# A change to a kernel

A Trainium2 kernel in Tile. Each change is traced through the code before it is run; then its result is given, and at the end why.

## The inputs

From the reference program:

~~~python
D_MODEL = 1024
BATCH = 1
SEQ = 512
DEPTH = 1
HEAD_DIM = 64
MIX_WIDTH = D_MODEL
NSA_WIDTH = MIX_WIDTH // 2
DSA_WIDTH = MIX_WIDTH - NSA_WIDTH
NSA_HEADS = NSA_WIDTH // HEAD_DIM
NSA_KV_HEADS = 2
NSA_KV_W = NSA_KV_HEADS * HEAD_DIM
DSA_HEADS = DSA_WIDTH // HEAD_DIM
DSA_KV_HEADS = 2
DSA_KV_W = DSA_KV_HEADS * HEAD_DIM
IDX_HEADS = 4
IDX_DIM = 64
CMP_BLOCK = 32
CMP_STRIDE = 16
CMP_HIDDEN = 256
SEL_BLOCK = 64
SEL_TOPN = 16
WINDOW = 512
DSA_TOPK_MAX = 256
ROPE_THETA = 10000.0
EPS = 1e-6
Q_BLOCK = 128
SEL_Q_BLOCK = 64
NEG = -1e30
FORCE = 1e6
ATTN_SCALE = HEAD_DIM ** -0.5
IN_WIDTHS = (NSA_WIDTH, NSA_KV_W, NSA_KV_W, NSA_KV_W, NSA_KV_W, NSA_KV_W, NSA_KV_W,
             3 * NSA_HEADS, NSA_WIDTH,
             DSA_WIDTH, DSA_KV_W, DSA_KV_W, IDX_HEADS * IDX_DIM, IDX_DIM, IDX_HEADS, DSA_WIDTH)
IN_COLS = sum(IN_WIDTHS)
DEPTH_2 = 2
LRU_WIDTH = D_MODEL
LRU_BLOCKS = 8
LRU_BLOCK_W = LRU_WIDTH // LRU_BLOCKS
CONV_W = 4
LRU_C = 8.0
MLA_HEADS = 8
def setup_inputs(seed=0):
    out = dict(first_inputs(seed))
    for name, value in second_inputs(seed + 1).items():
        if name != "x":
            out[name + "_2"] = value
    return out
def setup_inputs(seed=0):
    import zlib
    import numpy as np
    out = dict(_drawn_inputs(seed))
    spreads = {}
    factors = {'norm_gain': 8.0,
     'nsa_q_gain': 8.0,
     'nsa_kc_gain': 31.504,
     'nsa_ks_gain': 8.0,
     'nsa_kw_gain': 8.0,
     'cmp_pe_k': 8.0,
     'cmp_k_b1': 29.639,
     'cmp_pe_v': 12.041,
     'cmp_v_b1': 64.0,
     'dsa_q_gain': 8.0,
     'dsa_k_gain': 8.0,
     'conv_b_2': 200.0,
     'lru_ba_2': 200.0,
     'lru_bx_2': 200.0,
     'q_norm_g_2': 64.0,
     'kv_norm_g_2': 64.0,
     'final_norm_g_2': 143.72,
     'b_ada_2': 7.228,
     'conv_w_2': 7.153,
     'lru_wa_2': 64.0,
     'lru_wx_2': 22.332,
     'lru_a_param_2': 64.0,
     'w_ffn_in_2': 8.0,
     'w_ffn_out_2': 8.0}
    for name, (base, spread) in spreads.items():
        noise = np.random.default_rng([zlib.crc32(name.encode()), seed]).standard_normal(out[name].shape)
        drawn = base * np.exp(spread * noise) if base else spread * noise
        out[name] = __import__('jax').numpy.asarray(drawn.astype(out[name].dtype))
    for name, factor in factors.items():
        out[name] = (out[name] * factor).astype(out[name].dtype)
    return out
~~~

## The kernel

This version passes the check below. Parts that the changes do not touch are left out, as marked.

~~~python
from contextlib import ExitStack
import concourse.bass as bass
import concourse.tile as tile
from concourse import mybir
from concourse._compat import with_exitstack
F32 = mybir.dt.float32
F32R = mybir.dt.float32r
BF16 = mybir.dt.bfloat16
I32 = mybir.dt.int32
AF = mybir.ActivationFunctionType
ALU = mybir.AluOpType
AX = mybir.AxisListType
S = 512
NT = 4
D = 1024
KD = 8
NEG = -1e30
# ... lines 18 to 20 left out
KF = FF // 128
SEGS = [(0, 8), (8, 8), (16, 6)]
L2 = 2
VW = 67
MH = 8
FB = 10
AB = 2
# ... lines 28 to 33 left out
PI_HALF = 1.5707963267948966
# ... lines 35 to 38 left out
def hybrid_kernel(ctx: ExitStack, tc: tile.TileContext, a: dict, out: bass.AP):
    nc = tc.nc
    PSUM = bass.MemoryType.PSUM
    const = ctx.enter_context(tc.tile_pool(name="const", bufs=1))
    wpool = ctx.enter_context(tc.tile_pool(name="wpool", bufs=1))
    psp = ctx.enter_context(tc.tile_pool(name="psp", bufs=1, space=PSUM))
    NB = {"mm": 2, "s": 3, "pt": 2, "o": 1}
    class HP:
        def __init__(self, pool, counts):
            self.pool, self.counts = pool, counts
        def tile(self, shape, dt, tag, name, bufs=None):
            return self.pool.tile(shape, dt, tag=tag, name=name, bufs=bufs or self.counts[tag])
    pS = HP(ctx.enter_context(tc.tile_pool(name="pS", bufs=1)), {"sq": 2})
    def bank(tag):
        return psp.tile([128, 512], F32, tag=tag, name=tag, bufs=NB[tag])
    uid = [0]
    def name(s):
        uid[0] += 1
        return f"{s}{uid[0]}"
    def act(o, i, f=AF.Copy, **kw):
        nc.scalar.activation(o, i, f, **kw)
    def tt(o, x, y, op, e=None):
        (e or nc.vector).tensor_tensor(o, x, y, op)
    def sub_l(o, x, h):
        nc.vector.tensor_tensor(o, x, h.bitcast(F32), ALU.subtract)
    def split_s(h, l, x, s_):
        act(h, x, scale=s_)
        nc.vector.scalar_tensor_tensor(l, x, s_, h.bitcast(F32), ALU.mult, ALU.subtract)
    def split(h, l, x):
        act(h, x)
        sub_l(l, x, h)
    eng = {"wl": nc.vector}
    def wsplit(src, n, keep=False):
        raw = wpool.tile([128, 1024], F32, tag="raw", name=name("raw"), bufs=3)
        h = wpool.tile([128, 1024], F32R, tag="wh", name=name("wh"), bufs=3)
        l = wpool.tile([128, 1024], F32R, tag="wl", name=name("wl"), bufs=3)
        with tc.high_priority(offset=600):
            nc.sync.dma_start(raw[:, :n], src)
            act(h[:, :n], raw[:, :n])
            tt(l[:, :n], raw[:, :n], h[:, :n].bitcast(F32), ALU.subtract, eng["wl"])
        return (h, l, raw) if keep else (h, l)
    def urgent():
        return tc.high_priority(offset=100000)
    def wraw(src, n):
        raw = wpool.tile([128, 1024], F32, tag="raw", name=name("raw"), bufs=3)
        nc.sync.dma_start(raw[:, :n], src)
        return raw
    def drain(gen):
        for _ in gen:
            pass
# ... lines 89 to 91 left out
    def mm(o, l, r, start, stop):
        nc.tensor.matmul(o, l, r, start=start, stop=stop)
    ident = const.tile([128, 128], F32, name="ident")
    ident_b = const.tile([128, 128], BF16, name="ident_b")
# ... lines 96 to 98 left out
    small = const
    pwr = const.tile([128, 32], F32, name="pwr")
    nc.vector.memset(pwr, 0.5)
    act(pwr, pwr, scale=-1.0)
# ... lines 103 to 105 left out
    class Norm:
        def __init__(self):
            self.n = 0
        def add(self, x_kt):
            if self.n == 0:
                sq = self.acc = pX.tile([128, S], F32, name="sa")
            else:
                sq = pS.tile([128, S], F32, "sq", name("sq"))
            act(sq, x_kt, AF.Square)
            if self.n:
                tt(self.acc, self.acc, sq, ALU.add)
            self.n += 1
    def proj_T(hs, wh, wl, ps, c0=0, k0=0, k1=None, width=128, kstride=128, n=None):
        n = n or len(hs)
        first = last = True
        for k in range(k0, n if k1 is None else k1):
            h, l = hs[k]
            o = k * kstride + c0
            ah, al = wh[:, o:o + width], wl[:, o:o + width]
            mm(ps, ah, h, first and k == 0, False)
            mm(ps, ah, l, False, False)
            mm(ps, al, h, False, last and k == n - 1)
# ... lines 128 to 142 left out
    def proj_T_steps(hs, wh, wl, ps):
        for k in range(len(hs)):
            proj_T(hs, wh, wl, ps, k0=k, k1=k + 1)
            yield
# ... lines 147 to 151 left out
    mods, parts = [], [const.tile([128, 48, 2], F32, name="part")] * 2
    for l in range(L2):
        mods.append(const.tile([128, 48], F32, name=f"mod{l}"))
# ... lines 155 to 157 left out
                w = wpool.tile([128, 512], F32, tag="ada", name=name("ada"), bufs=AB)
# ... lines 159 to 165 left out
    DV, GP = nc.vector, nc.gpsimd
    procs = []
    def go(gen):
        p = [gen, 0]
        procs.append(p)
        step(p)
        return p
# ... lines 173 to 178 left out
        for _ in range(n):
# ... lines 180 to 184 left out
    def pe(ns):
        clock[0] += ns
        while clock[0] >= TICK:
            clock[0] -= TICK
            tick()
    def finish(p):
        while p in procs:
            step(p)
    plan = []
    loaded, ready, count = {}, {}, [0, 0, 0]
    def load_chunk():
        i = count[0]
        if i < len(plan):
            key, l, o, n, _ = plan[i]
            raw = wpool.tile([128, 1024], F32, tag="raw", name=name("raw"), bufs=3)
            nc.sync.dma_start(raw[:, :n], (a[key] if l is None else a[key][l])[:, o:o + n])
            loaded[i] = raw
            count[0] += 1
    def split_chunk(i):
        n, e = plan[i][3:]
        raw = loaded.pop(i)
# ... lines 206 to 208 left out
        h = wpool.tile([128, 1024], F32R, tag="wh", name=name("wh"), bufs=3)
        lo = wpool.tile([128, 1024], F32R, tag="wl", name=name("wl"), bufs=3)
# ... lines 211 to 213 left out
        if ahead[0] == 1 and e is GP:
            for c in (0, 512):
                p_ = slice(c, min(c + 512, n))
# ... lines 217 to 220 left out
    splitting = []
    ahead = [2]
    def run_ahead(i):
        yield 1
        while count[1] <= min(i + ahead[0], len(plan) - 1):
            k = count[1]
            count[1] += 1
            yield from split_chunk(k)
        if count[0] <= i + 3:
            load_chunk()
    def take(key, l, o, n):
# ... lines 232 to 238 left out
        while count[1] <= i:
            count[1] += 1
            finish(go(split_chunk(count[1] - 1)))
        splitting.append(go(run_ahead(i)))
        count[2] += 1
        return ready.pop(i)
    def later(n, gen):
        yield n
        yield from gen
    def w_dense(hs, w, ps, k0=0, k1=None, n=KD, need=None):
        for k in range(k0, n if k1 is None else k1):
            if need:
                need(k)
            proj_T(hs, w[0], w[1], ps, k0=k, k1=k + 1, n=n)
            tick()
    b1 = ctx.enter_context(ExitStack())
    pB = b1.enter_context(tc.tile_pool(name="pB", bufs=1, reuse_waits="tile"))
# ... lines 256 to 262 stand in the diff
    KAh = pB.tile([128, 6, S], F32R, name="KAh")
    KAl = pB.tile([128, 6, S], F32R, name="KAl")
    VA = pB.tile([128, NT, 3, 2, 2, 64], F32R, name="VA")
    rbx = pB.tile([128, S], F32, name="rbx")
    ngain = const.tile([128, 8], F32, name="ngain")
    rsx = pP.tile([128, NT], F32, name="rsx")
    CG = pP.tile([128, 5, NT, 64], F32, name="CG")
    SG = pP.tile([128, 5, NT, 64], F32, name="SG")
    def load_x():
        xs = []
        for hf in range(2):
            z_ = B.tile([128, 4, S], F32, "Z", name("x0"))
            for k in range(4):
                kt = hf * 4 + k
                nc.sync.dma_start(z_[:, k, :], a["xT"][:, kt * S:(kt + 1) * S])
                xs.append(z_[:, k, :])
                yield xs
    W1 = a["w1"]
    off = {}
    o_ = 0
    for nm_, w_ in (("E", 348), ("C", 384), ("A", 512), ("Dv", 384), ("kv", 256), ("Bq", 512), ("z", 1024)):
        off[nm_] = o_
        o_ += w_ * 8
    WD = {"E": 348, "C": 384, "A": 512, "Dv": 384, "Bq": 512}
    def plan1(o, n, e=None):
        plan.append(("w1", None, o, n, e or DV))
    def plan_n(key, cw=None, es=(DV, GP, DV, GP)):
        C = WD[key]
        for c in range(4):
            plan1(off[key] + c * 2 * C, 2 * C, es[c])
            if cw is not None:
                plan.append(("cw1", cw, c * 1024, 1024, None))
    plan_n("E")
    plan1(off["kv"], 1024, GP)
    plan_n("C", 0)
    plan1(off["kv"] + 1024, 1024, GP)
    plan_n("A", 1, (GP, GP, GP, GP))
    plan_n("Bq", None, (GP, GP, GP, GP))
# ... lines 301 to 306 stand in the diff
    load_chunk()
    next(xs0)
    next(xs0)
    load_chunk()
    next(xs0)
    next(xs0)
    load_chunk()
    for _ in xs0:
        pass
    nc.sync.dma_start(ident, a["cst"][:, 0:128])
# ... lines 317 to 328 left out
    cmpmask = cst[:, 0:128].rearrange("p (t c) -> p t c", t=NT)
    valid = cst[:, 128:132]
# ... lines 331 to 337 left out
    hs = []
    sax = P.tile([128, S], F32, "cp", name("sax"))
    def x_parts(k):
        h = H.tile([128, S], F32R, "H", name("hh"))
        l_ = H.tile([128, S], F32R, "H", name("hl"))
# ... lines 343 to 345 left out
    def x_square(k):
# ... lines 347 to 349 left out
        sq = P.tile([128, S], F32, "cp", name("sq"))
# ... lines 351 to 376 left out
    gates = pB.tile([128, NT, 24], F32, name="gates")
    wis = pB.tile([128, NT, 4], F32, name="wis")
    def dense_N(key, before=None, beside=None):
        C = WD[key]
# ... lines 381 to 387 left out
        for c in range(4):
# ... lines 389 to 391 left out
            for t in range(NT):
                ts = slice(t * 128, (t + 1) * 128)
# ... lines 394 to 414 left out
        ps = bank("pt")
        ts = slice(t * 128, (t + 1) * 128)
# ... lines 417 to 419 left out
        def fin():
            yield
            src = ps[:, :n * 128].rearrange("p (k q) -> p k q", k=n)
            halves = [(slice(e * 64, e * 64 + 64), slice(64 - e * 64, 128 - e * 64), dst[:, e:2 * n:2, ts])
                      for e in range(2)]
            for m, o_, d in halves:
                act(d[m], src[m])
            for m, o_, d in halves:
                sub_l(d[o_], src[m], d[m])
        go(fin())
    def to_k(dh, dl, R, t, n):
        ps = bank("pt")
        ts = slice(t * 128, (t + 1) * 128)
# ... lines 433 to 435 left out
        def fin():
            yield
            src = ps[:, :n * 128].rearrange("p (k q) -> p k q", k=n)
            act(dh[:, :, ts], src)
            sub_l(dl[:, :, ts], src, dh[:, :, ts])
        go(fin())
    QIK = H.tile([128, 8, S], F32R, "Q", name("QIK"))
    QN = H.tile([128, 8, S], F32R, "Q", name("QN"))
    KIh, KIl = QIK[:, 4, :], QIK[:, 5, :]
    QI = [QIK[:, h, :] for h in range(4)]
# ... lines 446 to 484 left out
                    r_ = pS.tile([128, 512], F32, "sq", name("rel"))
# ... lines 486 to 491 left out
    masks = {}
# ... lines 493 to 508 left out
    KK = [(KAh[:, h, :], KAl[:, h, :]) for h in range(6)]
# ... lines 510 to 565 left out
    VV = [VA[:, :, h // 2, h % 2] for h in range(6)]
# ... lines 567 to 573 left out
    KCh = pB.tile([128, 2, 32], F32R, name="KCh")
    KCl = pB.tile([128, 2, 32], F32R, name="KCl")
    VC = pB.tile([32, 2, 2, 64], F32R, name="VC")
# ... lines 577 to 582 left out
        ps = bank("s")
# ... lines 584 to 598 left out
        box = []
# ... lines 600 to 613 left out
    def cmp_end(s, ps):
# ... lines 615 to 624 left out
        if s == 0:
            k3 = kc[:31, 0:128].rearrange("p (g d) -> p g d", g=2)
            sq = kc[:31, 128:256].rearrange("p (g d) -> p g d", g=2)
# ... lines 628 to 641 left out
            tp = bank("pt")
# ... lines 643 to 653 left out
    ahead[0] = 1
# ... lines 655 to 678 left out
    ahead[0] = 2
    go(settled(cE, post_E))
    k0 = kv_tile(0)
    cC = dense_N("C", beside=cmp_step(0, k0))
    go(settled(cC, post_C))
    k1 = kv_tile(1)
    cA = dense_N("A", beside=cmp_step(1, k1))
    go(settled(cA, lambda c_: post_q(c_, 0, 0, QN)))
    cB = dense_N("Bq")
    QD = H.tile([128, 8, S], F32R, "Q", name("QD"))
    go(settled(cB, lambda c_: post_q(c_, 4, 1, QD)))
    go(settled(dense_N("Dv"), post_V))
    zt = [B.tile([128, 4, S], F32, "Z", name("z")) for _ in range(2)]
    def z_out(n, r, ps):
        yield
        z_ = zt[n][:, r, :]
        tt(z_, ps, rbx, ALU.mult)
        yield
        act(z_, z_, AF.Silu)
    for r in range(4):
        w = take("w1", None, off["z"] + r * 1024, 1024)
        ps = bank("mm")
        w_dense(hs, w, ps)
        go(z_out(0, r, ps))
# ... lines 703 to 890 stand in the diff
    isres = pp.tile([128, S], F32, name="isres")
# ... lines 892 to 897 stand in the diff
        u = rp.tile([128, 40], F32, name=name("spt"))
        ap_ = v
# ... lines 900 to 909 stand in the diff
        nc.vector.tensor_scalar(e, ap_, -1.0, 0.0, ALU.mult, ALU.max)
# ... lines 911 to 919 stand in the diff
        posr = rp.tile([128, S], I32, name="posr")
        nc.sync.dma_start(posr, bass.AP(tensor=a["posr"].tensor, offset=a["posr"].offset, ap=[[0, 128], [1, S]]))
        invf = rp.tile([128, 32], F32, name="invf")
        nc.sync.dma_start(invf, a["invf"])
# ... lines 924 to 932 stand in the diff
        kk = rp.tile([128, NT, 32], F32, name="kk")
        tt(ang, posf[:, :, None].to_broadcast([128, NT, 32]), invf[:, None, :].to_broadcast([128, NT, 32]), ALU.mult)
        nc.vector.tensor_scalar(kk, ang, INV_2PI, MAGIC, ALU.mult, ALU.add)
        nc.vector.tensor_scalar(kk, kk, MAGIC, None, ALU.subtract)
# ... lines 937 to 1033 stand in the diff
        new()
        yield
        sq = pS.tile([128, S], F32, "sq", name("sq"))
        if m == 0:
            st["acc"] = sq = Lp.tile([128, S], F32, "F", name("sa"))
        act(sq, x[m], AF.Square)
        if gain is not None:
            h, l_ = (Lp.tile([128, S], F32R, "R", name("xg")) for _ in range(2))
            act(h, x[m], scale=gain[:, m:m + 1])
            st["xg"].append((h, l_))
        yield
        if m:
            tt(st["acc"], st["acc"], sq, ALU.add)
        if gain is not None:
            nc.vector.scalar_tensor_tensor(l_, x[m], gain[:, m:m + 1], h.bitcast(F32), ALU.mult, ALU.subtract)
    def rms(acc):
# ... lines 1050 to 1061 left out
    def enter(st, gain, shift, weights):
        hs, first, box = [], [], {"n": 0}
# ... lines 1064 to 1102 left out
        xg = st["xg"]
# ... lines 1104 to 1117 left out
        ahead[0] = 2
# ... lines 1119 to 1135 left out
        hs, first, need = enter(st, sc1, mod, [w_in(0), w_in(1)])
        gw = {}
        def small_w(key, hf):
            raw = wpool.tile([128, 512], F32, tag="ada", name=name("gw"), bufs=AB)
# ... lines 1140 to 1160 left out
            sq = pS.tile([128, S], F32, "sq", name("sq"))
# ... lines 1162 to 1218 left out
            def fin():
                yield
                res = []
                for ps, b0 in pair_:
                    r_ = Lp.tile([128, S], F32, "F", name("ri"))
                    act(r_, ps, AF.Sigmoid, bias=vec[:, b0 + m:b0 + m + 1])
                    res.append(r_)
                ris[m] = res
                yield
                tt(res[1], res[1], xc, ALU.mult, nc.gpsimd)
# ... lines 1229 to 1231 left out
            def fin(ps):
                ga = gas[m] = Lp.tile([128, S], F32, "F", name("ga"))
                yield
                act(ga, ps, AF.Sigmoid)
            w_tile(8 + m, fin)
        def gate_b(m, beside=None):
            def fin(ps):
                g_ = gb[m] = Lp.tile([128, S], F32, "G", name("gb"))
                raw_gb.append(g_)
                yield
                act(g_, ps)
# ... lines 1243 to 1253 left out
                sq = sqs[m] = pS.tile([128, S], F32, "sq", name("a2"))
# ... lines 1255 to 1296 left out
            def fin():
                yield
                if g is None:
                    act(h, ps)
                    yield 2
                    sub_l(l_, ps, h)
                else:
                    act(h, ps, AF.Identity, scale=g)
                    yield 2
                    nc.vector.scalar_tensor_tensor(l_, ps, g, h.bitcast(F32), ALU.mult, ALU.subtract)
# ... lines 1307 to 1314 left out
        st = {"xg": [], "last": []}
        for p_ in range(4):
# ... lines 1317 to 1345 left out
        for _ in att:
            pass
        hs, first, need = enter(st, sc1[:, 8:16], mod[:, 24:32], [("ffi", l, k * 1024, 1024) for k in range(2)])
        if l == 0:
            pa = go(later(24, ada_steps(1, 0, 48, 4)))
        st = {"xg": [], "last": []}
        nxt = None
        for c0, n in SEGS:
# ... lines 1354 to 1401 left out
        pend = []
        def use():
            w, j, hf = pend.pop(0)
            nc.vector.scalar_tensor_tensor(w, w, 1.0, c_bc[:, hf * 512:(hf + 1) * 512], ALU.mult, ALU.mult,
                                           accum_out=parts[l][:, j, hf:hf + 1])
# ... lines 1407 to 1409 left out
                    w = wpool.tile([128, 512], F32, tag="ada", name=name("ada"), bufs=AB)
# ... lines 1411 to 1420 left out
        for hf in range(2):
# ... lines 1422 to 1425 left out
        wh, wl, _ = take("uqr", l, 0, 1024)
# ... lines 1427 to 1432 left out
            tmp = pS.tile([128, S], F32, "sq", name("rt"))
# ... lines 1434 to 1452 left out
    def mla(l, cq, ckv, kph, kpl, qr, gb, ys, sig_b, st, sc1, scale_f):
        hw, VS, QR, QK, PT, PS, due = {}, {}, {}, {}, {}, {}, {}
# ... lines 1455 to 1464 left out
            def fin():
                yield
                vh = Lp.tile([128, S], F32R, "R", name("vh"))
                vl = Lp.tile([128, S], F32R, "R", name("vl"))
                act(vh, ps)
                yield
                sub_l(vl, ps, vh)
                VS[hp].append((vh, vl))
# ... lines 1473 to 1527 left out
                sm = small.tile([128, 4], F32, tag="st", name=name("st"), bufs=12)
# ... lines 1529 to 1538 left out
        def turn2(hd, t):
# ... lines 1540 to 1550 left out
            def fin():
                src = tp[:, :(t + 1) * 128].rearrange("p (k q) -> p k q", q=128)
                act(h[:, :t + 1, ts], src)
                yield
                sub_l(l_[:, :t + 1, ts], src, h[:, :t + 1, ts])
            pe(107 * (t + 1))
            go(fin())
        def pv_head(hd):
# ... lines 1559 to 1569 left out
            def fin():
                last = hd == MH - 1
# ... lines 1572 to 1589 left out
        ahead[0] = 1
        yy = {}
        def wo2(m):
# ... lines 1593 to 1595 left out
        for i in range(n):
            hd, k = divmod(i, 4)
            last = hd + 1 == MH
# ... lines 1599 to 1621 left out
        w_dense(yy, w0, p0, 4, 5)
        turn2(*seq[n - 1])
        w_dense(yy, w0, p0, 5, 6)
        w1 = wo2(1)
        p1 = bank("mm")
        w_dense(yy, w1, p1, 0, 2)
        pv_head(MH - 1)
        w_dense(yy, w1, p1, 2, 7)
        w_dense(yy, w0, p0, 6)
        for m in range(KD):
            if m == 1:
                w_dense(yy, w1, p1, 7)
            elif m:
                p0 = bank("mm")
                w_dense(yy, wo2(m), p0)
# ... lines 1637 to 1643 stand in the diff
        finish(p)
    for rb in rms(st["acc"]):
        pass
    for kt in range(KD):
        o_ = Lp.tile([128, S], F32, "F", name("fo"))
        nc.vector.scalar_tensor_tensor(o_, x[kt], fgain[:, kt:kt + 1], rb, ALU.mult, ALU.mult)
        nc.sync.dma_start(out[kt * 128:(kt + 1) * 128, :], o_)
def _pack(w, cols, kt0=0, kt1=None):
    K = w.shape[0] // 128
    w = w.reshape(K, 128, w.shape[1])[kt0:kt1]
    w = w[:, :, cols]
    return w.transpose(1, 0, 2).reshape(128, -1)
def _layout(inp):
# ... lines 1657 to 1662 left out
    ident = np.eye(128, dtype=f)
    mask = np.where(ar(128)[None, :] <= ar(128)[:, None], f(0), f(NEG)).astype(f)
    inv1 = np.power(10000.0, -(ar(32, dtype=np.float64) / 32)).astype(f)
    def tab(pos):
        ang = (pos.astype(f)[:, None] * inv1[None, :]).astype(f).astype(np.float64)
# ... lines 1668 to 1688 left out
    E = np.concatenate([ar(2584, 2840), ar(2840, 2904), ar(2904, 2908), ar(1280, 1304)])
    C = np.concatenate([ar(768, 896), ar(1024, 1152), ar(2328, 2456)])
    Dv = np.concatenate([ar(896, 1024), ar(1152, 1280), ar(2456, 2584)])
    perm = [np.concatenate([ar(64) + (gg * 4 + r) * 64 for gg in range(2)]) for r in range(4)]
    parts = [_pack(w, E), _pack(w, C), _pack(w, ar(512)), _pack(w, Dv),
# ... lines 1694 to 1717 left out
    w2, vec, lwa, lwx, uqr, uqk, wo2, ffi, ffo = ([] for _ in range(9))
    for l in range(L2):
        w = g["w_in_2"][l]
        p_ = [_pack(w, ar(1024, 1472))]
# ... lines 1722 to 1724 left out
        vec.append(np.concatenate([_vec(cw[j]) for j in range(4)] + [
            _vec(g["conv_b_2"][l]), g["lru_ba_2"][l].T, g["lru_bx_2"][l].T, _vec(g["lru_a_param_2"][l]),
            _vec(g["q_norm_g_2"][l]), _vec(g["kv_norm_g_2"][l])], 1))
# ... lines 1728 to 1766 left out
~~~

## The check

Each version is built for the chip and then run in the instruction-level simulator with its race detector on. The run must end, and the outputs must be finite and agree with the reference within bounds. A version can fail by a data race, a semaphore race, a deadlock, NaN or inf, wrong values, a read of memory that it has not written, or a refusal by the build. The simulator fills memory that was never written with NaN and refuses most reads of bytes that still belong to an earlier tile. Tile gives a tile its slot at its first write; tiles of one tag take their slots in the order in which the code first writes them, while other ready work may be reordered; a deadlock over slots is found when the kernel is built.

## Change 1, to the kernel above

~~~diff
--- before.py
+++ after.py
@@ -256,7 +256,7 @@
     pH = b1.enter_context(tc.tile_pool(name="pH", bufs=1, reuse_waits="tile"))
     prep_ctx = ExitStack()
     pP = prep_ctx.enter_context(tc.tile_pool(name="pP", bufs=1, reuse_waits="tile", side="right"))
-    prep_ctx.enter_context(tc.manual_schedule())
+    ctx.enter_context(tc.manual_schedule())
     B = HP(pB, {"Z": 2})
     H = HP(pH, {"H": 16, "Q": 2})
     P = HP(pP, {"R": 3, "cp": 4})
@@ -301,6 +301,39 @@
     plan_n("Dv", None, (GP, GP, GP, GP))
     for r in range(4):
         plan1(off["z"] + r * 1024, 1024, (GP, GP, GP, GP)[r])
+    for r in range(4):
+        plan1(off["z"] + (4 + r) * 1024, 1024, GP)
+    for m in range(KD):
+        plan.append(("wo1", None, m * 1024, 1024, GP if m < 3 else DV))
+    GB = ((0, 1), (2, 3), (4,), (6, 7))
+    EP, EG = 3, 5
+    def chunks(key, l, o, n, count=1, e=None):
+        plan.extend((key, l, o + k * n, n, e or DV) for k in range(count))
+    for l in range(L2):
+        def w2_(k, e=None):
+            chunks("w2", l, 3584 + k * 1024, 1024, 1, e)
+        w2_(0), w2_(1)
+        for k in range(4):
+            chunks("w2", l, k * 896, 896, 1, DV if k % 2 else GP)
+        for p_ in range(4):
+            if p_:
+                w2_(2 * p_, GP), w2_(2 * p_ + 1, GP)
+            if p_ == 2:
+                chunks("uqr", l, 0, 1024, 1)
+            if p_ == EP:
+                w2_(16 + EG)
+            for k in range(2):
+                w2_(8 + 2 * p_ + k, DV if p_ == 2 else GP)
+            for m in GB[p_]:
+                if m == KD - 1:
+                    chunks("uqk", l, 0, 1024)
+                w2_(16 + m)
+        chunks("uqk", l, 1024, 1024, 3, GP)
+        chunks("wo2", l, 0, 1024, 3, GP)
+        chunks("wo2", l, 3072, 1024, 5)
+        for c0, n in SEGS:
+            chunks("ffi", l, 2 * c0 * 1024, 1024, 2 * n)
+            chunks("ffo", l, c0 * 1024, n * 128, KD)
     xs0 = load_x()
     x0 = next(xs0)
     nc.sync.dma_start(ngain, a["ngain"])
@@ -703,188 +736,224 @@
     while procs:
         tick()
     prep_ctx.close()
-    def z_proj(n):
-        for r in range(4):
-            wh, wl = wsplit(W1[:, off["z"] + (n * 4 + r) * 1024:off["z"] + (n * 4 + r + 1) * 1024], 1024)
-            ps = bank("mm")
-            yield from proj_T_steps(hs, wh, wl, ps)
-            tt(zt[n][:, r, :], ps, rbx, ALU.mult)
-            act(zt[n][:, r, :], zt[n][:, r, :], AF.Silu)
     pC = ctx.enter_context(tc.tile_pool(name="pC", bufs=1, reuse_waits="tile", side="right"))
     c_bc = pC.tile([128, D], F32, name="c_bc")
     nc.sync.dma_start(c_bc, bass.AP(tensor=a["c"].tensor, offset=a["c"].offset, ap=[[0, 128], [1, D]]))
     for l in range(L2):
         nc.sync.dma_start(mods[l], a["bada"][l])
     att_ctx = ExitStack()
-    A = HP(att_ctx.enter_context(tc.tile_pool(name="pA", bufs=1, side="right", reuse_waits="tile")), {"p": 10, "pth": 3, "ptl": 3, "pc": 1})
-    def head_softmax(q, kh, kl, t, coef, mask):
+    A = HP(att_ctx.enter_context(tc.tile_pool(name="pA", bufs=1, side="right", reuse_waits="tile")),
+           {"p": 10, "pth": 3, "ptl": 3, "pc": 1, "st": 5})
+    TS = (3, 0, 2, 1)
+    units = [(br, t, g) for t in TS for g in range(2) for br in range(2)] + [(2, t, g) for t in TS for g in range(2)]
+    probs, stats, due, pcs = {}, {}, {}, {}
+    def score(u, r):
+        br, t, g = u
+        hd = g * 4 + r
+        kh, kl = KK[br * 2 + g]
+        q = (QD if br == 2 else QN)[:, hd, t * 128:(t + 1) * 128]
         W = 128 * (t + 1)
         N = max(W, 256)
         ps = bank("s")
-        mm(ps[:, :N], q[:, t * 128:(t + 1) * 128], kh[:, :N], True, False)
-        mm(ps[:, :N], q[:, t * 128:(t + 1) * 128], kl[:, :N], False, False)
-        if mask is None:
+        mm(ps[:, :N], q, kh[:, :N], True, False)
+        mm(ps[:, :N], q, kl[:, :N], False, False)
+        if br == 2 and t:
+            mm(ps[:, :W], ident_b, masks[t], False, True)
+        else:
             mm(ps[:, t * 128:W], ident_b, mask_b, False, True)
-        else:
-            mm(ps[:, :W], ident_b, mask, False, True)
-        st = small.tile([128, 4], F32, tag="st", name=name("st"), bufs=12)
-        nc.vector.tensor_reduce(st[:, 1:2], ps[:, :W], AX.X, ALU.max, negate=True)
-        p = A.tile([128, 512], F32, "p", name("p"))
-        act(p[:, :W], ps[:, :W], AF.Exp, bias=st[:, 1:2], accum_out=st[:, 2:3])
-        nc.vector.reciprocal(st[:, 3:4], st[:, 2:3])
-        if coef is None:
-            nc.gpsimd.tensor_scalar(p[:, :W], p[:, :W], st[:, 3:4], 0.0, ALU.mult, ALU.add)
-        else:
-            nc.gpsimd.tensor_scalar(p[:, :W], p[:, :W], st[:, 3:4], coef, ALU.mult, ALU.mult)
-        return p
-    def split_pt(tp, n=128):
-        ph = A.tile([128, S], F32R, "pth", name("pth"))
-        pl = A.tile([128, S], F32R, "ptl", name("ptl"))
-        act(ph[:n], tp[:n])
-        sub_l(pl[:n], tp[:n], ph[:n])
-        return ph, pl
-    def turn(ps_list, kb):
+        if r == 0:
+            probs[u], due[u] = [], []
+            stats[u] = A.tile([128, 12], F32, "st", name("st"))
+        st = stats[u]
+        def fin():
+            yield
+            nc.vector.tensor_reduce(st[:, r:r + 1], ps[:, :W], AX.X, ALU.max, negate=True)
+            yield
+            p = A.tile([128, 512], F32, "p", name("p"))
+            act(p[:, :W], ps[:, :W], AF.Exp, bias=st[:, r:r + 1], accum_out=st[:, 4 + r:5 + r])
+            probs[u].append(p)
+            if r < 3:
+                return
+            yield
+            nc.vector.reciprocal(st[:, 8:12], st[:, 4:8])
+            for k in range(4):
+                p = probs[u][k][:, :W]
+                if br == 2:
+                    nc.gpsimd.tensor_scalar(p, p, st[:, 8 + k:9 + k], 0.0, ALU.mult, ALU.add)
+                else:
+                    c = (g * 4 + k) * 3 + br + 1
+                    nc.gpsimd.tensor_scalar(p, p, st[:, 8 + k:9 + k], gates[:, t, c:c + 1], ALU.mult, ALU.mult)
+        due[u].append(go(fin()))
+        pe(2 * N / 2.4 + (W if br == 2 else 128) / 2.4)
+    def cmp_probs(t):
+        ps = bank("s")
+        for h in range(8):
+            q_ = QN[:, h, t * 128:(t + 1) * 128]
+            mm(ps[:, h * 32:(h + 1) * 32], q_, KCh[:, h // 4, :], True, False)
+            mm(ps[:, h * 32:(h + 1) * 32], q_, KCl[:, h // 4, :], False, True)
+        stt = small.tile([128, 24], F32, tag="stc", name=name("stc"), bufs=2)
+        def fin():
+            yield 2
+            pc = pcs[t] = A.tile([128, 256], F32, "pc", name("pc"))
+            p3 = pc.rearrange("p (h c) -> p h c", h=8)
+            tt(p3, ps[:, :256].rearrange("p (h c) -> p h c", h=8), cmpmask[:, t, None, :].to_broadcast([128, 8, 32]), ALU.add)
+            nc.vector.tensor_reduce(stt[:, 0:8], p3, AX.X, ALU.max)
+            yield
+            tt(p3, p3, stt[:, 0:8, None].to_broadcast([128, 8, 32]), ALU.subtract, nc.gpsimd)
+            yield 2
+            act(pc, pc, AF.Exp)
+            yield
+            nc.vector.tensor_reduce(stt[:, 8:16], p3, AX.X, ALU.add)
+            nc.vector.reciprocal(stt[:, 16:24], stt[:, 8:16])
+            nc.vector.scalar_tensor_tensor(stt[:, 16:24], gates[:, t, 0::3], valid[:, t:t + 1], stt[:, 16:24], ALU.mult, ALU.mult)
+            yield
+            tt(p3, p3, stt[:, 16:24, None].to_broadcast([128, 8, 32]), ALU.mult, nc.gpsimd)
+        due["c", t] = [go(fin())]
+        pe(16 * 53)
+    def turned(srcs, n=128):
         tp = bank("pt")
         for r in range(4):
-            nc.tensor.transpose(tp[:, r * 128:(r + 1) * 128], ps_list[r][:, kb * 128:(kb + 1) * 128], ident)
-        return split_pt(tp)
-    def cmp_turn(t, g):
-        tp = bank("pt")
-        for r in range(4):
-            nc.tensor.transpose(tp[:32, r * 128:(r + 1) * 128], pcs[t][:, (g * 4 + r) * 32:(g * 4 + r + 1) * 32], ident)
-        return split_pt(tp, 32)
-    def pv(o, V, ph, pl, start, stop):
+            nc.tensor.transpose(tp[:n, r * 128:(r + 1) * 128], srcs[r], ident)
+        box = []
+        def fin():
+            yield
+            ph = A.tile([128, S], F32R, "pth", name("pth"))
+            act(ph[:n], tp[:n])
+            yield
+            pl = A.tile([128, S], F32R, "ptl", name("ptl"))
+            sub_l(pl[:n], tp[:n], ph[:n])
+            box.extend((ph[:n], pl[:n]))
+        p = go(fin())
+        pe(4 * 107)
+        return p, box
+    outs = {}
+    parts1 = []
+    def pv(p, box, V, key, start, end):
+        finish(p)
+        if start:
+            outs[key] = bank(("o", "o")[len(parts1) % 2])
+            parts1.append(key)
+        o = outs[key]
         v = V.rearrange("p a d -> p (a d)")
-        n = v.shape[0]
-        mm(o, v, ph[:n], start, False)
-        mm(o, v, pl[:n], False, stop)
-    mix = []
+        mm(o, v, box[0], start, False)
+        mm(o, v, box[1], False, end)
+        if end:
+            ends[key] = go(out_tile(o, *key))
+        pe(427)
+    ends = {}
+    MX = []
     def out_tile(o, g, t, br):
         z = zt[br]
         m, s_ = (slice(0, 64), slice(64, 128)) if g == 0 else (slice(64, 128), slice(0, 64))
+        last = br and t == TS[-1] and g
+        yield
         c = pS.tile([128, S], F32, "sq", name("oc"))
         act(c[m], o[s_])
+        yield
         tt(c[m], o[m], c[m], ALU.add)
         zz = z[m, :, t * 128:(t + 1) * 128]
-        tt(zz, zz, c[m].rearrange("p (r q) -> p r q", r=4), ALU.mult, None if br and t == TS[-1] else nc.gpsimd)
+        tt(zz, zz, c[m].rearrange("p (r q) -> p r q", r=4), ALU.mult, None if last else nc.gpsimd)
         if br and g:
-            mix_part(t)
-    pcs = {}
-    def cmp_probs(t):
-        ps = bank("s")
-        for h in range(8):
-            g = h // 4
-            q_ = QN[:, h, t * 128:(t + 1) * 128]
-            mm(ps[:, h * 32:(h + 1) * 32], q_, KCh[:, g, :], True, False)
-            mm(ps[:, h * 32:(h + 1) * 32], q_, KCl[:, g, :], False, True)
-        pc = A.tile([128, 256], F32, "pc", name("pc"))
-        p3 = pc.rearrange("p (h c) -> p h c", h=8)
-        stt = small.tile([128, 24], F32, tag="stc", name=name("stc"), bufs=2)
-        tt(p3, ps[:, :256].rearrange("p (h c) -> p h c", h=8), cmpmask[:, t, None, :].to_broadcast([128, 8, 32]), ALU.add)
-        nc.vector.tensor_reduce(stt[:, 0:8], p3, AX.X, ALU.max)
-        tt(p3, p3, stt[:, 0:8, None].to_broadcast([128, 8, 32]), ALU.subtract)
-        act(pc, pc, AF.Exp)
-        nc.vector.tensor_reduce(stt[:, 8:16], p3, AX.X, ALU.add)
-        nc.vector.reciprocal(stt[:, 16:24], stt[:, 8:16])
-        nc.vector.scalar_tensor_tensor(stt[:, 16:24], gates[:, t, 0::3], valid[:, t:t + 1], stt[:, 16:24], ALU.mult, ALU.mult)
-        tt(p3, p3, stt[:, 16:24, None].to_broadcast([128, 8, 32]), ALU.mult)
-        pcs[t] = pc
-    TS = (3, 0, 2, 1)
-    units = [(br, t, g) for t in TS for g in range(2) for br in range(2)] + [(2, t, g) for t in TS for g in range(2)]
-    probs = {}
-    LEAD, LAG = 2, 2
-    def s_step(u, r):
+            if not MX:
+                MX.append(H.tile([128, 8, S], F32R, "Q", name("MX")))
+            yield 1 if last else 3
+            ts = slice(t * 128, (t + 1) * 128)
+            act(MX[0][:, 0:4, ts], z[:, :, ts])
+            yield
+            tt(MX[0][:, 4:8, ts], z[:, :, ts], MX[0][:, 0:4, ts].bitcast(F32), ALU.subtract, None if last else nc.gpsimd)
+    def z_steps():
+        for r in range(4):
+            w = take("w1", None, off["z"] + (4 + r) * 1024, 1024)
+            ps = bank("mm")
+            for k in range(KD):
+                proj_T(hs, *w[:2], ps, k0=k, k1=k + 1)
+                if k == KD - 1:
+                    go(z_scaled(r, ps))
+                pe(640)
+                yield
+    def z_scaled(r, ps):
+        yield
+        tt(zt[1][:, r, :], ps, rbx, ALU.mult)
+        if r == 3:
+            yield
+            for k in range(4):
+                act(zt[1][:, k, :], zt[1][:, k, :], AF.Silu)
+    mix, early = [], []
+    def mix_first():
+        for r in range(4):
+            h = H.tile([128, S], F32R, "H", name("mh"))
+            l = H.tile([128, S], F32R, "H", name("ml"))
+            act(h, zt[0][:, r, :])
+            yield
+            tt(l, zt[0][:, r, :], h.bitcast(F32), ALU.subtract, nc.gpsimd)
+            mix.append((h, l))
+    def early_steps(b_):
+        w = take("wo1", None, len(early) * 1024, 1024)
+        ps = bank(b_)
+        early.append((w, ps))
+        for k in range(4):
+            proj_T(mix, *w[:2], ps, k0=k, k1=k + 1, n=8)
+            pe(640)
+            yield
+    def after_first():
+        for t in TS:
+            for g in range(2):
+                finish(ends[g, t, 0])
+        pm = go(mix_first())
+        for _ in range(5):
+            yield
+        finish(pm)
+        yield from early_steps("mm")
+    queue = [(u, r) for u in units for r in range(4)]
+    def run_scores(n):
+        for _ in range(min(n, len(queue))):
+            score(*queue.pop(0))
+    zs, more = z_steps(), after_first()
+    late = []
+    cmp_probs(TS[0])
+    done = 4 + 6
+    run_scores(done)
+    n_step = 0
+    for k, u in enumerate(units):
         br, t, g = u
-        hd = g * 4 + r
-        kh, kl = KK[br * 2 + g]
-        if br < 2:
-            if br == 0 and g == 0 and r == 0:
-                cmp_probs(t)
-            p = head_softmax(QN[:, hd], kh, kl, t, gates[:, t, hd * 3 + br + 1:hd * 3 + br + 2], None)
-        else:
-            p = head_softmax(QD[:, hd], kh, kl, t, None, masks[t][:, :128 * (t + 1)] if t else None)
-        probs.setdefault(u, []).append(p)
-    def attention():
-        late, scores_ = [], [(u, r) for u in units for r in range(4)]
-        def run_scores(n):
-            while scores_ and n > 0:
-                s_step(*scores_.pop(0))
-                n -= 1
-        def finish():
-            (ph, pl), V, o_, st_, en_, fin = late.pop(0)
-            pv(o_, V, ph, pl, st_, en_)
-            if fin:
-                out_tile(*fin)
-        done = 4 + LEAD
-        run_scores(done)
-        o = None
-        for k, (br, t, g) in enumerate(units):
-            if br != 1:
-                o = bank("o")
-            steps = [None] if br == 0 else []
-            steps += list(range(t + 1))
-            for j, kb in enumerate(steps):
-                goal = 4 * (k + 1) + LEAD + (4 * (j + 1) + len(steps) - 1) // len(steps)
-                run_scores(goal - done)
-                done = max(done, goal)
-                if kb is None:
-                    late.append((cmp_turn(t, g), VC[:, g], o, True, False, None))
-                else:
-                    end = br != 0 and kb == t
-                    late.append((turn(probs[br, t, g], kb), VV[br * 2 + g][:, kb], o, br == 2 and kb == 0, end,
-                                 (o, g, t, br // 2) if end else None))
-                yield
-                if len(late) > LAG:
-                    finish()
-        while late:
-            finish()
-    def mix_split(z, r):
-        h = H.tile([128, S], F32R, "H", name("mh"))
-        l = H.tile([128, S], F32R, "H", name("ml"))
-        split(h, l, z[:, r, :])
-        return h, l
-    MX = []
-    def mix_part(t):
-        if not MX:
-            MX.append(H.tile([128, 8, S], F32R, "Q", name("MX")))
-        ts = slice(t * 128, (t + 1) * 128)
-        act(MX[0][:, 0:4, ts], zt[1][:, :, ts])
-        sub_l(MX[0][:, 4:8, ts], zt[1][:, :, ts], MX[0][:, 0:4, ts])
-    early = []
-    def out_weights(m):
-        return wsplit(a["wo1"][:, m * 1024:(m + 1) * 1024], 1024)
-    def after_first():
-        for r in range(4):
-            mix.append(mix_split(zt[0], r))
-            yield
-        for m in range(2):
-            w = out_weights(m)
-            ps = bank("mm")
-            for k in range(4):
-                proj_T(mix, *w, ps, k0=k, k1=k + 1, n=8)
-                yield
-            early.append((w, ps))
-    zs = z_proj(1)
-    more = after_first()
-    fill4 = ada(0, 0, 16)
-    for k, _ in enumerate(attention()):
-        if k >= 34:
-            next(fill4, None)
-        if k < 50:
-            if k % 3 != 2:
-                next(zs, None)
-        else:
-            next(more, None)
+        if (br, g) == (1, 1) and k + 1 < 16:
+            cmp_probs(units[k + 1][1])
+        steps = ([None] if br == 0 else []) + list(range(t + 1))
+        for j, kb in enumerate(steps):
+            goal = 4 * (k + 1) + 6 + (4 * (j + 1) + len(steps) - 1) // len(steps)
+            run_scores(goal - done)
+            done = max(done, goal)
+            key = g, t, br // 2
+            if kb is None:
+                for p in due.pop(("c", t), ()):
+                    finish(p)
+                late.append((*turned([pcs[t][:, (g * 4 + r) * 32:(g * 4 + r + 1) * 32] for r in range(4)], 32),
+                             VC[:, g], key, True, False))
+            else:
+                for p in due.pop(u, ()):
+                    finish(p)
+                end = br != 0 and kb == t
+                late.append((*turned([p[:, kb * 128:(kb + 1) * 128] for p in probs[u]]),
+                             VV[br * 2 + g][:, kb], key, br == 2 and kb == 0, end))
+            if n_step < 50:
+                if n_step % 3 != 2:
+                    next(zs, None)
+            else:
+                next(more, None)
+            n_step += 1
+            if len(late) > 2:
+                pv(*late.pop(0))
+        probs[u] = None
+    drain(zs)
+    while late:
+        pv(*late.pop(0))
     drain(more)
-    drain(fill4)
-    mix += [(MX[0][:, r], MX[0][:, 4 + r]) for r in range(4)]
     att_ctx.close()
     pp = ctx.enter_context(tc.tile_pool(name="pp", bufs=1, reuse_waits="tile", side="right"))
     pX = ctx.enter_context(tc.tile_pool(name="pX", bufs=1, reuse_waits="tile", side="right"))
     x = []
     for xr in load_x():
         pass
-    nrm = Norm()
     CC2 = pp.tile([128, NT, 64], F32, name="CC2")
     SS2 = pp.tile([128, NT, 64], F32, name="SS2")
     nres = pp.tile([128, S], F32, name="nres")
@@ -892,6 +961,8 @@
     fgain = pp.tile([128, KD], F32, name="fgain")
     vecs = [pp.tile([128, VW], F32, name=f"vec{l}") for l in range(L2)]
     sps = []
+    rp_ctx = ExitStack()
+    rp = rp_ctx.enter_context(tc.tile_pool(name="rp", bufs=1, reuse_waits="tile", side="right"))
     def softplus8(v, rp):
         sp = pp.tile([128, 8], F32, tag="sp8", name=name("sp8"), bufs=2)
         sm = pp.tile([128, 8], F32, tag="sm8", name=name("sm8"), bufs=2)
@@ -900,10 +971,13 @@
         ab, e, w, d, ln = (u[:, k * 8:(k + 1) * 8] for k in range(5))
         act(ab, ap_, AF.Abs)
         act(e, ab, AF.Exp, scale=-1.0)
+        yield 2
         nc.vector.tensor_scalar(w, e, 1.0, None, ALU.add)
         nc.vector.tensor_scalar(d, w, -1.0, None, ALU.add)
         tt(d, e, d, ALU.subtract)
+        yield
         act(ln, w, AF.Ln)
+        yield 3
         nc.vector.reciprocal(w, w)
         tt(d, d, w, ALU.mult)
         tt(d, d, ln, ALU.add)
@@ -911,9 +985,7 @@
         tt(d, d, e, ALU.add)
         nc.vector.tensor_scalar(sp, d, 8.0, None, ALU.mult)
         nc.vector.tensor_scalar(sm, d, -8.0, None, ALU.mult)
-        return sp, sm
-    rp_ctx = ExitStack()
-    rp = rp_ctx.enter_context(tc.tile_pool(name="rp", bufs=1, reuse_waits="tile", side="right"))
+        sps.append((sp, sm))
     def tables():
         posi = rp.tile([128, NT], I32, name="posi")
         nc.sync.dma_start(posi, a["pos"])
@@ -924,9 +996,10 @@
         for l in range(L2):
             nc.sync.dma_start(vecs[l], a["vec"][l])
         nc.sync.dma_start(fgain, a["fgain"])
-        yield
+        yield 8
         nc.vector.tensor_scalar(isres, posr, 0.0, None, ALU.is_equal)
         nc.vector.tensor_scalar(nres, isres, -1.0, 1.0, ALU.mult, ALU.add)
+        yield 4
         posf = rp.tile([128, NT], F32, name="posf")
         nc.vector.tensor_copy(posf, posi)
         ang = rp.tile([128, NT, 32], F32, name="ang")
@@ -937,97 +1010,98 @@
         for piece in PI2:
             nc.vector.scalar_tensor_tensor(ang, kk, -piece, ang, ALU.mult, ALU.add)
         nc.vector.tensor_scalar(ang, ang, PI_LO, -PI_LO, ALU.min, ALU.max)
-        yield
+        yield 3
         act(SS2[:, :, 32:64], ang, AF.Sin)
+        act(kk, ang, AF.Abs)
+        yield 2
+        nc.vector.tensor_scalar(kk, kk, -1.0, PI_HALF, ALU.mult, ALU.add)
+        yield
+        act(CC2[:, :, 0:32], kk, AF.Sin)
         act(SS2[:, :, 0:32], SS2[:, :, 32:64], scale=-1.0)
-        act(kk, ang, AF.Abs)
-        nc.vector.tensor_scalar(kk, kk, -1.0, PI_HALF, ALU.mult, ALU.add)
-        act(CC2[:, :, 0:32], kk, AF.Sin)
         act(CC2[:, :, 32:64], CC2[:, :, 0:32])
-        yield
+        yield 4
         for l in range(L2):
-            sps.append(softplus8(vecs[l][:, 56:64], rp))
-            yield
-    def out_proj(acts, load, update, first, nacc=3, ksplit=4):
-        for m in range(len(first), nacc):
-            w = load(m)
-            ps = bank(("mm", "mm", "s")[m])
-            proj_T(acts, *w, ps, k1=ksplit)
-            first.append((w, ps))
-        for m in range(KD):
-            if m < nacc:
-                w, ps = first[m]
-                proj_T(acts, *w, ps, k0=ksplit)
-            else:
-                w = load(m)
-                ps = bank("mm")
-                proj_T(acts, *w, ps)
-            update(m, ps)
+            yield from softplus8(vecs[l][:, 56:64], rp)
+            yield 3
     def scales(mod):
         sc1 = small.tile([128, 16], F32, tag="sc1", name=name("sc1"), bufs=2)
         nc.vector.tensor_scalar(sc1[:, 0:8], mod[:, 8:16], 1.0, None, ALU.add)
         return sc1
-    def raw_part(m, gain, pool, tag):
-        h, l = (pool.tile([128, S], F32R, tag, name("xg")) for _ in range(2))
-        act(h, x[m], scale=gain[:, m:m + 1])
-        nc.vector.scalar_tensor_tensor(l, x[m], gain[:, m:m + 1], h.bitcast(F32), ALU.mult, ALU.subtract)
-        return h, l
-    xg = []
+    def ada_first():
+        pend = []
+        def use():
+            w, j, hf = pend.pop(0)
+            nc.vector.scalar_tensor_tensor(w, w, 1.0, c_bc[:, hf * 512:(hf + 1) * 512], ALU.mult, ALU.mult,
+                                           accum_out=parts[0][:, j, hf:hf + 1])
+        for j0 in (8, 0):
+            for j in range(j0, j0 + 8):
+                for hf in range(2):
+                    w = (rp if hf else wpool).tile([128, 512], F32, tag="ada", name=name("ada"), bufs=AB)
+                    nc.sync.dma_start(w, a["ada"][0, :, j * D + hf * 512:j * D + (hf + 1) * 512])
+                    pend.append((w, j, hf))
+                    if len(pend) >= 4:
+                        use()
+                    yield 2
+            while pend:
+                use()
+            for hf in range(2):
+                tt(mods[0][:, j0:j0 + 8], mods[0][:, j0:j0 + 8], parts[0][:, j0:j0 + 8, hf], ALU.add)
+            if j0:
+                box1.append(scales(mods[0]))
+    box1, xg = [], []
     XQ = H.tile([128, 8, S], F32R, "Q", name("XQ"))
-    def update1(m, ps):
+    sa = pX.tile([128, S], F32, name="sa")
+    def settle1(m, ps):
+        yield
         x_ = pX.tile([128, S], F32, tag=f"x{m}", name=f"x{m}")
         tt(x_, ps, xr[m], ALU.add)
         x.append(x_)
-        nrm.add(x_)
-        if m < 4:
-            xg.append(raw_part(m, sc1, H, "H"))
+        yield
+        if m == 0:
+            act(sa, x_, AF.Square)
+            return
+        sq = pS.tile([128, S], F32, "sq", name("sq"))
+        act(sq, x_, AF.Square)
+        yield
+        tt(sa, sa, sq, ALU.add)
+    def xg_parts():
+        while not box1:
+            yield
+        for m in range(KD):
+            while len(x) <= m:
+                yield
+            sc1 = box1[0]
+            if m < 4:
+                h, l = (H.tile([128, S], F32R, "H", name("xg")) for _ in range(2))
+            else:
+                h, l = XQ[:, 2 * (m - 4)], XQ[:, 2 * (m - 4) + 1]
+            act(h, x[m], scale=sc1[:, m:m + 1])
+            yield
+            nc.vector.scalar_tensor_tensor(l, x[m], sc1[:, m:m + 1], h.bitcast(F32), ALU.mult, ALU.subtract)
+            xg.append((h, l))
+    mix += [(MX[0][:, r], MX[0][:, 4 + r]) for r in range(4)]
+    jobs = [go(tables()), go(ada_first())]
+    xp = go(xg_parts())
+    drain(early_steps("mm"))
+    drain(early_steps("s"))
+    for p in ends.values():
+        finish(p)
+    for m in range(KD):
+        if m < 3:
+            w, ps = early[m]
+            w_dense(mix, w, ps, 4)
         else:
-            h, l = XQ[:, 2 * (m - 4)], XQ[:, 2 * (m - 4) + 1]
-            act(h, x_, scale=sc1[:, m:m + 1])
-            nc.vector.scalar_tensor_tensor(l, x_, sc1[:, m:m + 1], h.bitcast(F32), ALU.mult, ALU.subtract)
-            xg.append((h, l))
-        if m < 6:
-            next(tabs, None)
-    sc1 = scales(mods[0])
-    tabs = tables()
-    out_proj(mix, out_weights, update1, early)
-    drain(tabs)
+            w = take("wo1", None, m * 1024, 1024)
+            ps = bank("mm")
+            w_dense(mix, w, ps)
+        sp_ = go(settle1(m, ps))
+    for p in (*jobs, sp_, xp):
+        finish(p)
+    sc1 = box1[0]
     rp_ctx.close()
     b1.close()
     MS = 192.0 ** -0.5
     Lp = HP(ctx.enter_context(tc.tile_pool(name="block2", bufs=1, reuse_waits="tile")), {"R": 20, "PT": 4, "G": 16, "F": FB, "qr": 1})
-    ctx.enter_context(tc.manual_schedule())
-    GB = ((0, 1), (2, 3), (4,), (6, 7))
-    EP, EG = 3, 5
-    def chunks(key, l, o, n, count=1, e=None):
-        plan.extend((key, l, o + k * n, n, e or DV) for k in range(count))
-    for l in range(L2):
-        def w2_(k, e=None):
-            chunks("w2", l, 3584 + k * 1024, 1024, 1, e)
-        w2_(0), w2_(1)
-        for k in range(4):
-            chunks("w2", l, k * 896, 896, 1, DV if k % 2 else GP)
-        for p_ in range(4):
-            if p_:
-                w2_(2 * p_, GP), w2_(2 * p_ + 1, GP)
-            if p_ == 2:
-                chunks("uqr", l, 0, 1024, 1)
-            if p_ == EP:
-                w2_(16 + EG)
-            for k in range(2):
-                w2_(8 + 2 * p_ + k, DV if p_ == 2 else GP)
-            for m in GB[p_]:
-                if m == KD - 1:
-                    chunks("uqk", l, 0, 1024)
-                w2_(16 + m)
-        chunks("uqk", l, 1024, 1024, 3, GP)
-        chunks("wo2", l, 0, 1024, 3, GP)
-        chunks("wo2", l, 3072, 1024, 5)
-        for c0, n in SEGS:
-            chunks("ffi", l, 2 * c0 * 1024, 1024, 2 * n)
-            chunks("ffo", l, c0 * 1024, n * 128, KD)
-    for k in range(3):
-        load_chunk()
     clock[0] = 0.0
     POOL_L = (2, 4, 6)
     def settle_x(m, st, gain, new):
@@ -1637,7 +1711,7 @@
             def new(m=m, ps=p1 if m == 1 else p0):
                 nc.vector.scalar_tensor_tensor(x[m], ps, mods[l][:, 16 + m:17 + m], x[m], ALU.mult, ALU.add)
             st["last"].append(go(settle_x(m, st, sc1[:, 8:16], new)))
-    st = {"xg": xg, "last": [], "acc": nrm.acc}
+    st = {"xg": xg, "last": [], "acc": sa}
     for l in range(L2):
         st, sc1 = layer(l, st, sc1)
     for p in st["last"]:
~~~

### Trace

1. The hunks in order.
- `manual_schedule` moves from `prep_ctx` to `ctx`, so emission order now governs attention and the output projection too.
- The plan gains z 4..7, eight `wo1` chunks and the layer chunks.
- Attention becomes processes. `LEAD` 2 becomes a literal 6. Tag "p" keeps 10 slots, and "st" is new with 5. Banks: "s" 3, "pt" 2, "o" 1, "mm" 2.
- z and early steps go through `take` and `pe`.
- `softplus8` and `tables` gain yields.
- `update1` becomes `settle1` and `xg_parts`, and `ada_first` is new with "ada" tiles in `rp` and `wpool`.
- The later plan and load lines go, and `acc` becomes `sa`.

2. Plan order. The takes run z 4..7, then `wo1` 0, 1, 2 through `len(early)`, then `wo1` 3..7. The appended plan has the same order, so no key is missed.

3. Step count. For each t the br 0/1 units give 2(2t+3) steps: 18+6+14+10 = 48. Branch 2 gives 8+2+6+4 = 20. The total is 68. `z_steps` needs 32 yields, and trips 0..49 with `n_step % 3 != 2` make 34 calls, so z ends before `more` starts. At trip i, `pv` takes entry i-2, so trip 49 sets `ends[1,1,0]` (entry 47). `after_first` first reads `ends` in trip 50. The key exists by then.

4. H slots. `hs` holds 16 and is read last by the z steps. The `mix` tiles (8) are written from trip 50 on, and the `xg` tiles (8) take the rest. For "Q", QD takes QIK's slot, MX takes QN's and XQ takes QD's. Each successor is written after its predecessor's last use, so these fit.

5. Do the "p" slots hold the new lead? The removed code had `done = 4 + LEAD` with LEAD 2, so at the last step of unit k the scores reached 4(k+1)+2+4 = 4k+10. With unit k's four tiles still unread, that is ten live tiles, exactly `"p": 10`. The new code has `goal = 4 * (k + 1) + 6 + ...`, which reaches 4k+14, while "p" stays 10. Four tiles could be missing, depending on when a tile is first written.

6. First trips by hand. `run_scores(10)` emits scores 0..9 and their tiles fill slots 0..9. Unit 0 is (0, 3, 0), so `steps` is [None, 0, 1, 2, 3].
- j=0: goal = 4+6+(4+4)//5 = 11, so score 10 is emitted. Its `fin` yields twice, then runs `p = A.tile(... "p" ...)` and `act(p[:, :W], ps[:, :W], AF.Exp, ...)`. This is the eleventh tile and needs slot 0, which holds `probs[(0,3,0)][0]`.
- That tile is read by transposes `p[:, kb * 128:(kb + 1) * 128]` at j=1..4. Its last read is at j=4.

7. When is that Exp emitted? Score 10 has W 512, so it adds 2*512/2.4 + 128/2.4 = 480 to the clock. The j=0 turn adds 428 and the z step 640. At j=1 score 11 adds 480, the turn 428 and the z step 640. That is about 3100 before j=2. The value of TICK is left out. `w_dense` calls `tick()` once per k, and a k step is charged 640 elsewhere, which points to a tick of that order. Two ticks then pass well before j=2. Even a much larger tick leaves the Exp early, since the j=2 turn's process is created later.

8. Does an Exp waiting for its slot hold anything that j=4 needs? Each turn takes `bank("pt")`, with 2 slots. The j=4 bank reuses j=2's, freed by that turn's `act(ph[:n], tp[:n])` and `sub_l`. That `act` is on ScalarE, emitted after score 10's Exp. The Trainium skill's PSUM page states that ScalarE queues are strict FIFO. The chain closes:
- Exp 10 waits for slot 0, freed only after j=4's transposes;
- those transposes wait for the "pt" bank of j=2;
- that bank waits for j=2's `act(ph)`, behind Exp 10 on ScalarE.

9. Could something open the cycle? `finish(p)` on `due.pop(u)` covers only unit 0's scores, which already hold slots. `finish(p)` in `pv` forces a turn's emission but cannot put it ahead of an Exp already emitted. `probs[u] = None` drops a Python reference after the last step and adds no earlier release; the transposes at j=4 still read the tile. Reordering ScalarE's work could open it, but the region is now inside `manual_schedule`. The builder's treatment of that is not printed; keeping the written order is its evident purpose.

10. "st" slots: units k..k+3 are live, four against 5, so no shortage there.

11. A second place: `early` holds `wh` slots of `wo1` 0, 1, 2 with 3 slots and `ahead[0]` 2. `take` of `wo1` 1 starts `run_ahead`, which splits `wo1` 3 and needs the slot of `wo1` 0, last read at m=0. That read also needs all of MX, whose last `act` for t=1 comes a few ticks after the final `pv`. If the split's `act` is emitted first, ScalarE blocks again. The lines that time it are left out, so this is only possible.

12. Single "o" bank: in the tail, `pv` of entry 66 starts a new bank one `pe(427)` after entry 65's end. TensorE may wait for reads emitted later, but those reads sit on queues that do not depend on entry 66. This resolves itself.

13. Weighing. The shortage of "p" slots is met in the first unit and does not depend on close timing: lead 6 needs 14 tiles, 10 exist, and the turns share ScalarE's queue with the blocked Exp. The `wh` question comes later and is less certain. The forecast is a slot deadlock, found at build.

Verdict before the run: it deadlocks (chance of passing: 22 in 100).

### Result

The version deadlocked.

~~~text
DeadlockException: Deadlock detected!
Tile raw342_2686 (needed by I-2687, InstDMACopy from kernel.py::200) is waiting for a slot of tag 'raw' of pool 'wpool' (bufs=3); all of that tag's slots are held by raw218_1837, raw242_2024, raw284_2282.
Tile p236_1995 (needed by I-1996, InstActivation from kernel.py::59) is waiting for a slot of tag 'p' of pool 'pA' (bufs=10); all of that tag's slots are held by p224_1912, p225_1914, p226_1922, p228_1937, p229_1951, p230_1953, p231_1960, p233_1972, p234_1985, p235_1987.
Tile pt_2041 (needed by I-2042, InstMatmult from kernel.py::816) is waiting for a slot of tag 'pt' (without tag= or offset=, a tile's tag is its name) of pool 'psp' (bufs=2); all of that tag's slots are held by pt_1990, pt_2012.
If the tiles on a line above must be live at the same time, raise bufs= for their tag or give some of them another tag.
  line 1837, in kernel: with _tile.TileContext(nc) as tc:
~~~

## Trying a fix

Steps 5 to 8 found it: p236 is the eleventh "p" tile, p224 to p235 hold all ten slots, and pt_2041 waits behind that Exp. Lead 2 needs exactly ten. Step 11's `wh` order is the same slip, mended by finishing `ends` before the early takes.

~~~diff
--- before.py
+++ after.py
@@ -912,5 +912,5 @@
     late = []
     cmp_probs(TS[0])
-    done = 4 + 6
+    done = 4 + 2
     run_scores(done)
     n_step = 0
@@ -921,5 +921,5 @@
         steps = ([None] if br == 0 else []) + list(range(t + 1))
         for j, kb in enumerate(steps):
-            goal = 4 * (k + 1) + 6 + (4 * (j + 1) + len(steps) - 1) // len(steps)
+            goal = 4 * (k + 1) + 2 + (4 * (j + 1) + len(steps) - 1) // len(steps)
             run_scores(goal - done)
             done = max(done, goal)
@@ -1083,8 +1083,8 @@
     jobs = [go(tables()), go(ada_first())]
     xp = go(xg_parts())
+    for p in ends.values():
+        finish(p)
     drain(early_steps("mm"))
     drain(early_steps("s"))
-    for p in ends.values():
-        finish(p)
     for m in range(KD):
         if m < 3:
~~~

Unit k then ends with scores through 4k+9, so at most ten "p" tiles are unread and each later Exp follows the transposes that free its slot. No space is added; four more slots would take 8 KiB per partition. Finishing `ends` first puts the MX writes ahead of the split of `wo1` 3. What remains is a second fault in the moved schedule, the `raw` loads or the tail, resting partly on left-out lines. Chance of passing: 72 in 100.

The patched version passed the check.

The pass confirms that lead 2 ends the shortage of "p" slots; the patched version was not run on a chip. The patch cures the fault for the check and gives up the lead of 6. Raising `"p": 10` to 14 is the other place, space permitting. The move of `finish(p)` adds order, and no run tested it alone. "is the same slip" rests on left-out lines and stays unproven. Speed was not timed.

## Why change 1 failed

The deciding rule comes from the message and the code: under the written order, a "p" tile waits at its first write while ten others hold the tag, and what frees a slot may not wait for work that stands behind that write on ScalarE. In the first kernel `LEAD` 2 stopped the scores at 4k+10 while unit k was still being read, so ten slots were enough; its attention also lay outside the manual schedule.

On a chip. The build stops while the instructions are being ordered, so no program exists and nothing reaches a chip.

The trace in hindsight. Steps 5 to 8 decided it, and the forecast of a deadlock held. Step 8's chain holds, but the message shows it closing one rotation earlier than the j=4 transposes that the step names. It has the third pt tile, likely j=2, waiting while the two before it, likely j=0 and j=1, hold the banks. Step 7 rested on a guess at TICK; I-1996 coming right after the four transposes into pt_1990 settles it. Its sentence "Even a much larger tick leaves the Exp early" goes too far: score 10's Exp stands behind two yields and a turn's `act` behind one, so if no tick fell before j=2's turn was created, that `act` could be emitted before the Exp. The counts 48, 68, 34, 14 and 480 hold.

Step 11's doubt, which rests on left-out lines, was not tested alone. The patched version finishes `ends` before the takes of `wo1` 1 and 2, so the MX writes come before the early split of `wo1` 3. Its pass does not show whether that move was needed. Step 9's reliance on written order agrees with both results.

To carry over. When a change raises how far a producer runs ahead, or puts it under a manual schedule, recount the tag's live tiles up to the last read of the oldest. If they exceed the slots, check whether the blocked first write stands, on an in-order engine, ahead of anything that those reads need, such as the evacuation of a bank.
